# A change to a kernel

A Trainium2 kernel in raw Bass. Each change is traced through the code before it is run; then its result is given, and at the end why.

## The inputs

From the reference program:

~~~python
D_MODEL = 1024
BATCH = 1
SEQ = 512
DEPTH = 1
HEAD_DIM = 64
SB_HEADS = 8
SA_HEADS = 8
SA_KV_HEADS = 2
IDX_HEADS = 8
IDX_DIM = 32
TOPK_MAX = 256
Q_BLOCK = 128
D_FF = 4 * D_MODEL
EPS = 1e-6
SB_W = SB_HEADS * HEAD_DIM
SA_QW = SA_HEADS * HEAD_DIM
SA_KVW = SA_KV_HEADS * HEAD_DIM
IDX_QW = IDX_HEADS * IDX_DIM
SPLIT_SIZES = (SB_W, SB_W, SB_W, SA_QW, SA_KVW, SA_KVW, IDX_QW, IDX_DIM, IDX_HEADS, D_MODEL, D_MODEL)
PROJ_W = SB_W * 3 + SA_QW + 2 * SA_KVW + IDX_QW + IDX_DIM + IDX_HEADS + 2 * D_MODEL
kernel_name = "hybrid_stickbreak_dsa_gated_block"
_drawn_inputs = setup_inputs
def setup_inputs(seed: int = 0) -> dict:
    key = jax.random.key(seed)
    ks = jax.random.split(key, 16)
    L = DEPTH
    def nrm(k, shape, fan_in):
        return jax.random.normal(k, shape, jnp.float32) * (fan_in ** -0.5)
    def gain(k, shape):
        return 1.0 + 0.02 * jax.random.normal(k, shape, jnp.float32)
    return {
        "x": jax.random.normal(ks[0], (BATCH, SEQ, D_MODEL), jnp.float32),
        "norm_mix": gain(ks[1], (L, D_MODEL)),
        "w_in": nrm(ks[2], (L, D_MODEL, PROJ_W), D_MODEL),
        "q_norm_sb": gain(ks[3], (L, HEAD_DIM)),
        "k_norm_sb": gain(ks[4], (L, HEAD_DIM)),
        "q_norm_sa": gain(ks[5], (L, HEAD_DIM)),
        "k_norm_sa": gain(ks[6], (L, HEAD_DIM)),
        "w_branch_sb": nrm(ks[7], (L, SB_W, D_MODEL), SB_W),
        "w_branch_sa": nrm(ks[8], (L, SA_QW, D_MODEL), SA_QW),
        "w_out": nrm(ks[9], (L, D_MODEL, D_MODEL), D_MODEL),
        "norm_mlp": gain(ks[10], (L, D_MODEL)),
        "w_ff1": nrm(ks[11], (L, D_MODEL, D_FF), D_MODEL),
        "w_ff2": nrm(ks[12], (L, D_FF, D_MODEL), D_FF),
    }
def setup_inputs(seed=0):
    import zlib
    import numpy as np
    out = dict(_drawn_inputs(seed))
    spreads = {}
    factors = {'q_norm_sb': 8.0, 'k_norm_sb': 8.0, 'q_norm_sa': 8.0, 'k_norm_sa': 8.0, 'norm_mlp': 3.367}
    for name, (base, spread) in spreads.items():
        noise = np.random.default_rng([zlib.crc32(name.encode()), seed]).standard_normal(out[name].shape)
        drawn = base * np.exp(spread * noise) if base else spread * noise
        out[name] = __import__('jax').numpy.asarray(drawn.astype(out[name].dtype))
    for name, factor in factors.items():
        out[name] = (out[name] * factor).astype(out[name].dtype)
    return out
~~~

## The kernel

This version passes the check below. Parts that the changes do not touch are left out, as marked.

~~~python
from contextlib import ExitStack
import concourse.bass as bass
from concourse import mybir
ALU = mybir.AluOpType
ACT = mybir.ActivationFunctionType
AX = mybir.AxisListType
F32 = mybir.dt.float32
F32R = mybir.dt.float32r
I32 = mybir.dt.int32
BF16 = mybir.dt.bfloat16
P = 128
S = 512
D = 1024
FF = 4 * D
TB = S // P
KD = D // P
HD = 64
SBH = 8
SAH, SAKV = 8, 2
GQ = SAH // SAKV
IXH, IXD = 8, 32
TOPK = min(256, S // 4)
EPS = 1e-6
MASKED = -1e30
TAKEN = -3e38
C_QSB, C_KSB, C_VSB, C_QSA, C_KVI = 0, 512, 1024, 1536, 2048
C_KW = 2560
C_GATE = 2600
RAW, CUT, SLAB = 4, 2, 2048
GROUPS = [C_KVI, C_QSB, C_KSB, C_QSA, C_VSB]
KVI, QSB, KSB, QSA, VSB = range(5)
SL_PROJ = 0
SL_GATE = SL_PROJ + 2 * len(GROUPS)
SL_BR = SL_GATE + 8
SL_OUT = SL_BR + 4
SL_FF = SL_OUT + 4
FG = 4
SL_END = SL_FF + 8 * FG
ZCOL = [0, 512, 1024, 896]
ZW = 1280
WARM = (8, 27)
def block_kernel(nc, x, norm_mix, w_in, q_norm_sb, k_norm_sb, q_norm_sa, k_norm_sa,
                 w_branch_sb, w_branch_sa, w_out, norm_mlp, w_ff1, w_ff2, out):
    ctx = ExitStack()
    with ctx:
        def sb(name, shape, dt, where=ctx):
            return where.enter_context(nc.sbuf_tensor(name, shape, dt))
        def sem(name):
            return ctx.enter_context(nc.semaphore(name))
# ... lines 50 to 103 left out
        def slot(j, n=1):
            return gates[:, j:j + n, :].rearrange("p a b -> p (a b)")
        x_tok = gates[:, 0:8, :].rearrange("p (m a) b -> p m (a b)", m=TB)
        xres = x_tok
        SQ = 8
        def rows_t(u):
            return slot((10 if u < 8 else 12) + u % 2)
# ... lines 111 to 122 left out
        MOFF = [0, 128, 384, 768]
# ... lines 124 to 129 left out
        ps = ctx.enter_context(nc.psum_tensor("ps", [P, 8 * S], F32))
        def bank(j, a=0, b=S):
            return ps[:, j * S + a:j * S + b]
# ... lines 133 to 160 left out
        def rows(w, r0, nk, c0, nc_):
            return w[r0:r0 + nk * P, c0:c0 + nc_].rearrange("(k p) c -> p k c", p=P)
# ... lines 163 to 185 left out
        def slab_arrived(i):
            n = sum(len(slab_source(j)) for j in range(i % RAW, i + 1, RAW))
            return raw_in[i % RAW], 16 * n
# ... lines 189 to 204 left out
        def of_group(at, j, g):
            semaphore, first = at(SL_FF + 8 + j)
            step = at(SL_FF + 16 + j)[1] - first
            return semaphore, step * (g - 1) + first
        def cut_slot(i, part, k, nk):
            w = SLAB // nk
            slab = part[:, i % CUT, :]
            if i == SL_FF:
                slab = cut3_hi if part is cut_hi else cut3_lo
            return slab[:, k * w:(k + 1) * w]
        def act_cut(i, part=0, parts=1):
            if part == 0:
                nc.scalar.wait_ge(*slab_arrived(i))
                if i >= CUT and i != SL_FF:
                    nc.scalar.wait_ge(*slab_used(i - CUT))
            w = SLAB // parts
            cut = nc.scalar.activation(cut_slot(i, cut_hi, part, parts), raw[:, i % RAW, part * w:(part + 1) * w], ACT.Copy)
            if part == parts - 1:
                cut.then_inc(hi_done, 1)
        def act_cut_ff(g, j):
            i = SL_FF + 8 + j
            nc.scalar.wait_ge(*of_group(slab_arrived, j, g))
            nc.scalar.wait_ge(*of_group(lambda n: slab_used(n - CUT), j, g))
            nc.scalar.activation(cut_slot(i, cut_hi, 0, 1), raw[:, i % RAW, :], ACT.Copy).then_inc(hi_done, 1)
        def dve_cut_ff(g, j):
            i = SL_FF + 8 + j
            nc.vector.wait_ge(hi_done, 8 * g + SL_FF + j + 1)
            nc.vector.tensor_tensor(cut_slot(i, cut_lo, 0, 1), raw[:, i % RAW, :], cut_slot(i, cut_hi, 0, 1).bitcast(F32),
                                    ALU.subtract).then_inc(lo_done, 1)
        def dve_cut(i, part=0, parts=1):
            nc.vector.wait_ge(hi_done, i + 1)
            w = SLAB // parts
            cut = nc.vector.tensor_tensor(cut_slot(i, cut_lo, part, parts), raw[:, i % RAW, part * w:(part + 1) * w],
                                          cut_slot(i, cut_hi, part, parts).bitcast(F32), ALU.subtract)
            if part == parts - 1:
                cut.then_inc(lo_done, 1)
        def stationary_weights(i, k, nk, col, dst, rhs_hi, rhs_lo, start, stop):
            w_hi = cut_slot(i, cut_hi, k, nk)[:, col:col + P]
            w_lo = cut_slot(i, cut_lo, k, nk)[:, col:col + P]
            nc.tensor.matmul(dst, w_hi, rhs_hi, start=start, stop=False)
            nc.tensor.matmul(dst, w_hi, rhs_lo, start=False, stop=False)
            return nc.tensor.matmul(dst, w_lo, rhs_hi, start=False, stop=stop)
        def moving_weights(i, k, dst, l_hi, l_lo, start, stop):
            w_hi, w_lo = cut_slot(i, cut_hi, k, 4), cut_slot(i, cut_lo, k, 4)
            nc.tensor.matmul(dst, l_hi, w_hi, start=start, stop=False)
            nc.tensor.matmul(dst, l_hi, w_lo, start=False, stop=False)
            return nc.tensor.matmul(dst, l_lo, w_hi, start=False, stop=stop)
        def sa_head(n):
            r, g = divmod(n % 8, SAKV)
            return GQ * g + r
# ... lines 255 to 257 left out
            def load(i):
                if i >= RAW:
                    sp.wait_ge(lo_done, i - RAW + 1)
                for p0, np_, nk, src in slab_source(i):
                    dst = raw[p0:p0 + np_, i % RAW, :].rearrange("p (k c) -> p k c", k=nk)
                    sp.dma_start(dst, src).then_inc(raw_in[i % RAW], 16)
# ... lines 264 to 312 left out
        def _(pool):
            count = [0]
            def link(ins):
                count[0] += 1
                ins.then_inc(pool_self, 1)
                pool.wait_ge(pool_self, count[0])
# ... lines 319 to 329 left out
            def rows_rsqrt(m):
                pool.wait_ge(row_sq, m + 1)
                link(pool.tensor_scalar(row_ms[:, m:m + 1], row_ss[:, m:m + 1], 1.0 / D, EPS, ALU.mult, ALU.add))
                pool.tensor_tensor(row_r[:, m:m + 1], row_ms[:, m:m + 1], minus_half[:, 0:1],
                                   ALU.pow).then_inc(row_ready, 1)
# ... lines 335 to 337 left out
            for g in range(4):
                nh = 2 if g == KVI else 8
                for m in range(TB):
                    if g == KVI and m == 2:
                        pool.memset(kz_sa[:, :, :], 0.0).then_inc(q_zero, 1)
                    if g == KSB and m != 2:
                        b = (1, 2, None, 3)[m]
                        pool.wait_ge(score_done, 8 * b)
                        diag = topmask[b][:, b * P:(b + 1) * P]
# ... lines 347 to 363 left out
            for n in range(32):
# ... lines 365 to 368 left out
                if n % 8 == 0:
                    if b:
                        pool.wait_ge(mask_ready, b)
                    link(pool.tensor_scalar(bias, dist[:, (3 - b) * P:S], -0.5, None, ALU.mult))
                    pool.tensor_tensor(bias, bias, topmask[b], ALU.add).then_inc(bias_done, 1)
                else:
                    pool.wait_ge(bias_done, n)
                    pool.tensor_scalar(bias, sa_bias[(n - 1) % 4][:, 0:w], 2.0 ** (sa_head(n - 1) - sa_head(n)), None,
                                       ALU.mult).then_inc(bias_done, 1)
            for f in range(8):
# ... lines 379 to 388 left out
        def _(act):
            A = nc.scalar.activation
            def norm_square(m, src, junk):
                A(junk, src, ACT.Square, accum_out=row_ss[:, m:m + 1]).then_inc(row_sq, 1)
            def norm_hi(u, dst):
                m, hf = divmod(u % 8, 2)
                act.wait_ge(nt_gained, u + 1)
                A(dst[:, 4 * hf:4 * hf + 4, m * P:(m + 1) * P],
                  rows_t(u).rearrange("p (a b) -> p a b", a=4), ACT.Copy).then_inc(nt_hi, 1)
# ... lines 398 to 420 left out
            def square(n):
                g, m = divmod(n, TB)
                act.wait_ge(proj_done, n + 1)
                if n >= 1:
                    act.wait_ge(ss_done, n)
                w = P if g == KVI else S
                A(slot(2)[:, 0:w], bank(m, 0, w), ACT.Square).then_inc(sq_done, 1)
# ... lines 428 to 447 left out
            def index_start():
                act.wait_ge(wT_done, 1)
                A(w_tok[:, :, :], bank(7, 0, TB * IXH).rearrange("p (a b) -> p a b", a=TB), ACT.Copy,
                  scale=IXH ** -0.5).then_inc(w_ready, 1)
                act.wait_ge(ix_stacked, 20 * 16)
                A(q_stack[:, 0:4, :], q_in[:, 0:4, :], ACT.Copy).then_inc(ix_ready, 1)
            def index_relus(part):
                for u in range(4 * part, 4 * part + 4):
                    w = (u // 8 + 2) * P
                    act.wait_ge(rel_done, u + 1)
                    if u >= 2:
                        act.wait_ge(score_done, u - 1)
                    A(rel[u % 2][:, 0:w], bank(6 + u % 2, 0, w), ACT.Relu, scale=IXD ** -0.5).then_inc(relu_done, 1)
# ... lines 461 to 486 left out
            def zset(h):
                return ps[:, 3 * (h % 2) * S:3 * (h % 2) * S + ZW]
            def log_part(h):
                act.wait_ge(z_done, h + 1)
                if h >= 2:
                    act.wait_ge(tri_done, h - 1)
                buf = lg[:, h % 2, :]
                A(buf, zset(h), ACT.Abs).then_inc(act_self, 1)
                act.wait_ge(act_self, 2 * h + 1)
                A(buf, buf, ACT.Exp, scale=-1.0).then_inc(act_self, 1)
                act.wait_ge(act_self, 2 * h + 2)
                A(buf, buf, ACT.Ln, bias=1.0).then_inc(ln_done, 1)
            def gate_out(f):
                act.wait_ge(gate_done, f + 1)
                A(gates[:, f, :], bank(7), ACT.Exp, scale=-1.0).then_inc(gate_exp, 1)
            glns = [0]
            def gate_sigmoid(f):
                act.wait_ge(gate_exp, f + 1)
                A(gates[:, f, :], gates[:, f, :], ACT.Ln, bias=1.0).then_inc(gate_ln, 1)
                glns[0] += 1
                act.wait_ge(gate_ln, glns[0])
                A(gates[:, f, :], gates[:, f, :], ACT.Exp, scale=-1.0).then_inc(gsb_ready if f < 8 else gsa_ready, 1)
# ... lines 509 to 541 left out
                if n % 4 == 3 and n >= 7:
                    gate_sigmoid(7 + n // 4)
            act.wait_ge(pv_done, 8)
            act.wait_ge(pt_out, 32)
            act.wait_ge(osb_out, 4)
            for c in range(8):
                if c == 4:
                    act.wait_ge(osa_out, 8)
                A(b_hi[:, c, :], (oT_sb if c < 4 else qT_sa)[:, c % 4, :], ACT.Copy).then_inc(o_hi, 1)
            gate_out(15)
            gate_sigmoid(15)
            act_cut(SL_BR + 1)
            for q in range(4):
                if q < 4:
                    act_cut(SL_BR + 2 + q)
                if q % 2:
                    for j in range(4):
                        f = 4 * (q // 2) + j
                        act.wait_ge(mg_sum, f + 1)
                        A(a_hi[:, f, :], gates[:, f, :], ACT.Copy).then_inc(mg_hi, 1)
            act_cut(SL_OUT + 2)
            act_cut(SL_OUT + 3)
            act_cut(SL_FF)
            for m in range(TB + 1):
                if m < TB:
                    act.wait_ge(wo_out, 4 + m + 1)
                    act.wait_ge(row_sq, TB + m)
                    norm_square(TB + m, xres[:, m, :], slot(14, 2))
                if m >= 1:
                    norm_hi(8 + 2 * (m - 1), b_hi)
                    norm_hi(9 + 2 * (m - 1), b_hi)
            act_cut(SL_FF + 1)
            def ff1_hidden(g, c):
                act.wait_ge(f1_done, 8 * g + c + 1)
                A(ff_relu[c % 2], bank(6 + c % 2), ACT.Relu).then_inc(f1_relu, 1)
                act.wait_ge(f1_sq, 8 * g + c + 1)
                A(a_hi[:, c, :], ff_sq[c % 2], ACT.Copy).then_inc(f1_hi, 1)
            for j in range(6):
                if j < 4:
                    ff1_hidden(0, 2 * j)
                    ff1_hidden(0, 2 * j + 1)
                act_cut(SL_FF + j + 2)
            with act.Fori(1, FG) as g:
                act_cut_ff(g, 0)
                act_cut_ff(g, 1)
                for j in range(6):
                    if j < 4:
                        ff1_hidden(g, 2 * j)
                        ff1_hidden(g, 2 * j + 1)
                    act_cut_ff(g, j + 2)
        @block.vector
        def _(dve):
            count = [0]
            def link(ins):
                count[0] += 1
                ins.then_inc(dve_self, 1)
                dve.wait_ge(dve_self, count[0])
            V = nc.vector
            dve.wait_ge(ident_done, 1)
            dve.wait_ge(const_made, 1)
            V.memset(cold_b[:, :], 0.0)
            V.tensor_copy(const_r[:, :, :], const_f[:, 0:2, :])
            V.tensor_copy(ident_b, ident[:, :])
            V.tensor_copy(mask_b, mask_f).then_inc(const_cut, 1)
            def norm_scale(m, dst, src):
                dve.wait_ge(row_ready, m + 1)
                V.tensor_scalar(dst, src, row_r[:, m:m + 1], None, ALU.mult).then_inc(row_scaled, 1)
            def norm_gain(u, g0):
                hf = u % 2
                dve.wait_ge(nt_done, u + 1)
                if u >= 2:
                    dve.wait_ge(nt_cut, u - 1)
                V.tensor_tensor(rows_t(u).rearrange("p (a b) -> p a b", a=4),
                                bank(4 + u % 2).rearrange("p (a b) -> p a b", a=4),
                                gain[:, g0 + 4 * hf:g0 + 4 * hf + 4].unsqueeze(2).to_broadcast([P, 4, P]),
                                ALU.mult).then_inc(nt_gained, 1)
            def norm_lo(u, hi, lo):
                m, hf = divmod(u % 8, 2)
                at = (slice(None), slice(4 * hf, 4 * hf + 4), slice(m * P, (m + 1) * P))
                dve.wait_ge(nt_hi, u + 1)
                V.tensor_tensor(lo[at], rows_t(u).rearrange("p (a b) -> p a b", a=4), hi[at].bitcast(F32),
                                ALU.subtract).then_inc(nt_cut, 1)
            def norm_block(m, g0, hi, lo):
                for u in (2 * m, 2 * m + 1):
                    norm_gain(u, g0)
                for u in (2 * m, 2 * m + 1):
                    norm_lo(u, hi, lo)
            norm_scale(0, x_tok[:, 0, :], x_tok[:, 0, :])
            dve.wait_ge(gain_ready, 1)
            norm_block(0, 0, a_hi, a_lo)
            for m in range(1, TB):
                norm_scale(m, x_tok[:, m, :], x_tok[:, m, :])
                if m < 3:
                    dve_cut(m - 1)
                if m >= 2:
                    norm_block(m - 1, 0, a_hi, a_lo)
            norm_block(3, 0, a_hi, a_lo)
            dve.wait_ge(kw_hi_done, 1)
            V.tensor_tensor(kw_lo, kw_raw, kw_hi.bitcast(F32), ALU.subtract).then_inc(kw_cut, 1)
            def topk_steps():
                for b in range(1, TB):
                    dve.wait_ge(causal_done, b)
                    for r in range(TOPK // 8):
                        link(V.max(best8[:, :], topmask[b]))
                        link(V.match_replace(out=topmask[b], in_to_replace=best8[:, :], in_values=topmask[b],
                                             imm_value=TAKEN))
                        yield
                    V.tensor_scalar(topmask[b], topmask[b], TAKEN * 0.5, MASKED, ALU.is_gt, ALU.mult).then_inc(mask_ready, 1)
                    yield
            steps = topk_steps()
            def topk(n):
                for _ in range(n):
                    next(steps, None)
            def head_sums(n):
                g, m = divmod(n, TB)
                nh = 2 if g == KVI else 8
                dve.wait_ge(sq_done, n + 1)
                if n >= 2:
                    dve.wait_ge(hr_done, n - 1)
                V.tensor_reduce(head_ss[:, n % 2, 0:nh], slot(2)[:, 0:nh * HD].rearrange("p (h d) -> p h d", d=HD),
                                AX.X, ALU.add).then_inc(ss_done, 1)
            def head_scaled(n):
                g, m = divmod(n, TB)
                nh = 2 if g == KVI else 8
                if n >= 2:
                    dve.wait_ge(tr_done, n - 1)
                dve.wait_ge(hr_done, n + 1)
                r = head_r[:, n % 2, 0:nh]
                if g == KVI:
                    V.tensor_copy(v_sa[:, m, :], bank(m, P, 2 * P))
                    V.tensor_copy(tok[n % 2][:, P:3 * P], bank(m, 2 * P, 4 * P))
                if g == QSA:
                    V.tensor_tensor(tok[n % 2].rearrange("p (r g d) -> p g r d", g=2, d=HD),
                                    bank(m).rearrange("p (g r d) -> p g r d", g=2, d=HD),
                                    r.rearrange("p (g r) -> p g r", g=2).unsqueeze(3).to_broadcast([P, 2, 4, HD]),
                                    ALU.mult).then_inc(proj_out, 1)
                else:
                    V.tensor_tensor(tok[n % 2][:, 0:nh * HD].rearrange("p (h d) -> p h d", d=HD),
                                    bank(m, 0, nh * HD).rearrange("p (h d) -> p h d", d=HD),
                                    r.unsqueeze(2).to_broadcast([P, nh, HD]), ALU.mult).then_inc(proj_out, 1)
            def index_scores(part):
                for u in range(4 * part, 4 * part + 4):
                    b, h = u // 8 + 1, u % 8
                    dve.wait_ge(relu_done, u + 1)
                    src, wgt = rel[u % 2][:, 0:(b + 1) * P], w_tok[:, b, h:h + 1]
                    if h == 0:
                        V.tensor_scalar(topmask[b], src, wgt, None, ALU.mult).then_inc(score_done, 1)
                    else:
                        dve.wait_ge(score_done, u)
                        V.scalar_tensor_tensor(out=topmask[b], in0=src, scalar=wgt, in1=topmask[b],
                                               op0=ALU.mult, op1=ALU.add).then_inc(score_done, 1)
            for g in range(5):
                if g == KVI:
                    head_sums(0)
                    head_scaled(0)
                    head_sums(1)
                    head_scaled(1)
                    head_sums(2)
                if g == QSB:
                    for m in range(TB):
                        dve.wait_ge(qix_hi, m + 1)
                        t = slice(m * P, (m + 1) * P)
                        V.tensor_tensor(q_parts[1][:, :, t], bank(4 + m % 2, P, 3 * P).rearrange("p (a b) -> p a b", a=2),
                                        q_parts[0][:, :, t].bitcast(F32), ALU.subtract).then_inc(tr_out, 1)
                if g == KSB:
                    dve.wait_ge(w_ready, 1)
                    index_scores(0)
                    index_scores(1)
                if g != KSB:
                    dve_cut(2 * g + 2)
                if g < 4:
                    if g == KVI:
                        dve.wait_ge(kix_done, 1)
                        link(V.tensor_copy(k_parts[0][0:IXD, :], bank(6)[0:IXD, :]))
                        V.tensor_tensor(k_parts[1][0:IXD, :], bank(6)[0:IXD, :], k_parts[0][0:IXD, :].bitcast(F32),
                                        ALU.subtract)
                        V.tensor_copy(kw_sb[32:40, :], bank(6)[32:40, :]).then_inc(kix_out, 1)
                    if g == KSB:
                        for m in range(TB):
                            index_scores(2 + m)
                            if m < 3:
                                head_sums(4 * g + m)
                            if m in (1, 2):
                                head_scaled(4 * g + m - 1)
                            if m == 1:
                                dve_cut(2 * g + 2)
                    for m in range(2 if g in (KVI, KSB) else 0, TB):
                        if g in (QSB, QSA) or m == 3:
                            head_sums(4 * g + m)
                        if g == QSB and m == 3:
                            dve.wait_ge(ix_stacked, 20 * 16)
                            V.tensor_copy(k_stack[:, :], k_in)
                            V.tensor_copy(q_stack[:, 4:8, :], q_in[:, 4:8, :]).then_inc(ix_ready, 1)
                        if g >= KSB:
                            topk(1)
                        head_scaled(4 * g + m)
                else:
                    for m in range(TB):
                        dve.wait_ge(proj_done, 16 + m + 1)
                        V.tensor_copy(v_sb[:, m, :], bank(m)).then_inc(proj_out, 1)
                        topk(1)
                dve_cut(2 * g + 3)
                if g in (KSB, QSA):
                    topk(4)
            def zset(h):
                return ps[:, 3 * (h % 2) * S:3 * (h % 2) * S + ZW]
            def softplus(h):
                buf = lg[:, h % 2, :]
                dve.wait_ge(ln_done, h + 1)
                link(V.scalar_tensor_tensor(out=buf, in0=zset(h), scalar=0.0, in1=buf, op0=ALU.max, op1=ALU.add))
                if h >= 1:
                    dve.wait_ge(tri_done, h)
                link(V.tensor_copy(sp_hi[:, :], buf))
                V.tensor_tensor(sp_lo[:, :], buf, sp_hi[:, :].bitcast(F32), ALU.subtract).then_inc(sp_done, 1)
            def sa_values_out(u):
                b, rp = divmod(u, 2)
                dve.wait_ge(pv_done, u + 1)
                V.tensor_copy(qT_sa[:, 2 * rp:2 * rp + 2, b * P:(b + 1) * P],
                              bank(4 + u % 2, 0, 2 * P).rearrange("p (a b) -> p a b", a=2)).then_inc(osa_out, 1)
            def sa_logits(n):
                w, j = (n // 8 + 1) * P, n % 4
                dve.wait_ge(s_done, n + 1)
                dve.wait_ge(bias_done, n + 1)
                dve.wait_ge(tri_done, 7 if n < 2 else 8)
                if n >= 4:
                    dve.wait_ge(pt_done, n - 3)
                V.tensor_tensor_reduce(out=sa_s[j][:, 0:w], in0=bank(n % 2, 0, w), in1=sa_bias[j][:, 0:w],
                                       scale=-1.0, scalar=3.0e38, op0=ALU.add, op1=ALU.min,
                                       accum_out=snmax[:, j:j + 1]).then_inc(smax_done, 1)
            def pair_out(c):
                dve.wait_ge(av_done, c + 1)
                V.tensor_copy(oT_sb[:, c, :], bank(6)).then_inc(osb_out, 1)
            for h in range(SBH):
                softplus(h)
                if h % 2 == 0 and h:
                    dve_cut(SL_GATE + 1 + h // 2)
                topk(2 if h == 0 else 3)
                if h % 2 == 0 and h:
                    pair_out(h // 2 - 1)
            sa_logits(0)
            sa_logits(1)
            for n in range(2, 32 + 2):
                if n == 4:
                    pair_out(3)
                if n < 32:
                    sa_logits(n)
                q = n - 2
                w, j = (q // 8 + 1) * P, q % 4
                dve.wait_ge(p_done, q + 1)
                link(V.reciprocal(rcp_l[:, j:j + 1], sum_p[:, j:j + 1]))
                V.tensor_scalar(sa_s[j][:, 0:w], sa_s[j][:, 0:w], rcp_l[:, j:j + 1], None, ALU.mult).then_inc(pn_done, 1)
                topk(0 if n < 8 else 1 if n < 20 else 60)
                if n % 8 in (5, 6) and n < 32:
                    dve_cut(SL_GATE + 5 + n // 8, n % 8 - 5, 2)
                if n >= 8 and n % 4 == 0:
                    sa_values_out(n // 4 - 2)
            sa_values_out(7)
            for c in range(8):
                dve.wait_ge(o_hi, c + 1)
                V.tensor_tensor(b_lo[:, c, :], (oT_sb if c < 4 else qT_sa)[:, c % 4, :],
                                b_hi[:, c, :].bitcast(F32), ALU.subtract).then_inc(o_cut, 1)
            dve_cut(SL_BR + 1)
            for q in range(4):
                dve_cut(SL_BR + 2 + q)
                dve.wait_ge(*((gsb_ready, 8) if q % 2 == 0 else (gsa_ready, 4 * (q // 2) + 4)))
                for j in range(4):
                    f = 8 * (q % 2) + 4 * (q // 2) + j
                    dve.wait_ge(br_done, 4 * q + j + 1)
                    V.tensor_tensor(gates[:, f, :], bank(4 * (q % 2) + j), gates[:, f, :], ALU.mult).then_inc(br_out, 1)
                if q % 2:
                    for j in range(4):
                        f = 4 * (q // 2) + j
                        dve.wait_ge(mg_hi, f + 1)
                        V.tensor_tensor(a_lo[:, f, :], gates[:, f, :], a_hi[:, f, :].bitcast(F32),
                                        ALU.subtract).then_inc(mg_cut, 1)
            def add_to_x(n, m):
                part = xres[:, m, n * 512:(n + 1) * 512]
                return V.tensor_tensor(part, bank(m), part, ALU.add)
            dve_cut(SL_OUT + 2)
            for m in range(TB):
                dve.wait_ge(x2_in[m], 16)
                dve.wait_ge(wo_done, m + 1)
                add_to_x(0, m).then_inc(wo_out, 1)
            dve_cut(SL_OUT + 3)
            dve_cut(SL_FF)
            for m in range(TB + 1):
                if m < TB:
                    dve.wait_ge(wo_done, 4 + m + 1)
                    add_to_x(1, m).then_inc(wo_out, 1)
                    norm_scale(TB + m, xn2[m % 2], xres[:, m, :])
                if m >= 1:
                    norm_block(TB + m - 1, 8, b_hi, b_lo)
            dve_cut(SL_FF + 1)
            def ff1_square(g, c, first=False):
                dve.wait_ge(f1_relu, 8 * g + c + 1)
                if not first:
                    dve.wait_ge(f1_cut, 8 * g + c - 1)
                V.scalar_tensor_tensor(out=ff_sq[c % 2], in0=bank(6 + c % 2), scalar=0.0, in1=ff_relu[c % 2],
                                       op0=ALU.max, op1=ALU.mult).then_inc(f1_sq, 1)
            def ff2_add(g, n):
                for m in range(TB):
                    dve.wait_ge(f2_done, 8 * g + 4 * n + m + 1)
                    add_to_x(n, m).then_inc(f2_out, 1)
            for j in range(6):
                if j < 4:
                    ff1_square(0, 2 * j, j == 0)
                    ff1_square(0, 2 * j + 1, j == 0)
                if j == 5:
                    ff2_add(0, 0)
                dve_cut(SL_FF + j + 2)
            with dve.Fori(1, FG) as g:
                dve_cut_ff(g, 0)
                ff2_add(g - 1, 1)
                dve_cut_ff(g, 1)
                for j in range(6):
                    if j < 4:
                        ff1_square(g, 2 * j)
                        ff1_square(g, 2 * j + 1)
                    if j == 5:
                        ff2_add(g, 0)
                    dve_cut_ff(g, j + 2)
            ff2_add(FG - 1, 1)
        @block.tensor
        def _(pe):
            T = nc.tensor
            def norm_turn(m, src):
                pe.wait_ge(row_scaled, m + 1)
                for hf in range(2):
                    u = 2 * m + hf
                    if u >= 2:
                        pe.wait_ge(nt_gained, u - 1)
                    for k in range(4):
                        t = T.transpose(bank(4 + u % 2, k * P, (k + 1) * P),
                                        src[:, (4 * hf + k) * P:(4 * hf + k + 1) * P], ident[:, :])
                    t.then_inc(nt_done, 1)
            def keep_warm(n):
                for _ in range(n):
                    T.matmul(bank(6), ident_b, cold_b[:, :], start=True, stop=True)
            pe.wait_ge(const_cut, 1)
            keep_warm(WARM[0])
            pe.wait_ge(ident_done, 1)
            pe.wait_ge(gains_in, 96)
            T.transpose(bank(7, 0, 20), gain_rows[:, :], ident[0:20, 0:20]).then_inc(gain_t, 1)
            def slab_ready(i):
                pe.wait_ge(lo_done, i + 1)
            def project_part(g, half, m, between=None):
                for k in range(4):
                    kk, t = 4 * half + k, slice(m * P, (m + 1) * P)
                    mm = moving_weights(SL_PROJ + 2 * g + half, k, bank(m), a_hi[:, kk, t], a_lo[:, kk, t],
                                        start=(kk == 0), stop=(kk == 7))
                    if between is not None:
                        between(k)
                return mm
            def project(g, half, index=False):
                slab_ready(SL_PROJ + 2 * g + half)
                for m in range(TB):
                    if half == 0:
                        pe.wait_ge(proj_out, 4 * (g - 1) + m + 1)
                    u0 = 4 * (4 * half + m - 2)
                    if index and u0 == 0:
                        pe.wait_ge(ix_ready, 2)
                        pe.wait_ge(w_ready, 1)
                    mm = project_part(g, half, m, (lambda k: index_logits(u0 + k)) if index and u0 >= 0 else None)
                    if half == 1:
                        mm.then_inc(proj_done, 1)
                    elif m == TB - 1:
                        mm.then_inc(half_done, 1)
                    if half == 0:
                        turn(4 * (g - 1) + m)
            def turn(n):
                g, m = divmod(n, TB)
                pe.wait_ge(proj_out, n + 1)
                if n >= 2:
                    pe.wait_ge(tr_out, n - 1)
                for k in range(3 if g == KVI else 4):
                    t = T.transpose(bank(4 + n % 2, k * P, (k + 1) * P), tok[n % 2][:, k * P:(k + 1) * P], ident[:, :])
                t.then_inc(tr_done, 1)
            norm_turn(0, x_tok[:, 0, :])
            keep_warm(WARM[1])
            norm_turn(1, x_tok[:, 1, :])
            for m in range(TB):
                pe.wait_ge(nt_cut, 2 * m + 2)
                if m == 0:
                    slab_ready(0)
                project_part(KVI, 0, m)
                if m == 0:
                    slab_ready(1)
                if m == 1:
                    norm_turn(2, x_tok[:, 2, :])
                project_part(KVI, 1, m).then_inc(proj_done, 1)
                if m == 1:
                    norm_turn(3, x_tok[:, 3, :])
            pe.wait_ge(kw_cut, 1)
            for k in range(KD):
                T.matmul(bank(6)[0:40, :], kw_hi[:, k, :], a_hi[:, k, :], start=(k == 0), stop=False)
                T.matmul(bank(6)[0:40, :], kw_hi[:, k, :], a_lo[:, k, :], start=False, stop=False)
                mm = T.matmul(bank(6)[0:40, :], kw_lo[:, k, :], a_hi[:, k, :], start=False, stop=(k == KD - 1))
            mm.then_inc(kix_done, 1)
            def index_weights():
                pe.wait_ge(kix_out, 1)
                for m in range(TB):
                    t = T.transpose(bank(7, m * IXH, (m + 1) * IXH), kw_sb[32:40, m * P:(m + 1) * P], ident[32:40, 32:40])
                t.then_inc(wT_done, 1)
            def index_logits(u):
                b, h = u // 8 + 1, u % 8
                if u >= 2:
                    pe.wait_ge(relu_done, u - 1)
                T.matmul(bank(6 + u % 2, 0, (b + 1) * P), q_stack[:, h, b * P:(b + 1) * P],
                         k_stack[:, 0:(b + 1) * P], start=True, stop=True).then_inc(rel_done, 1)
            for g in range(1, 5):
                if g == KSB:
                    index_weights()
                project(g, 0, g == KSB)
                project(g, 1, g == KSB)
            def zt(h, i, t0=None):
                t0 = i if t0 is None else t0
                a = 3 * (h % 2) * S + ZCOL[i]
                return ps[:, a + (t0 - i) * P:a + (4 - i) * P]
            def logits(h):
                c = h // 2
                if h >= 2:
                    pe.wait_ge(a_done, h - 1)
                for i in range(4):
                    T.matmul(zt(h, i), kT_sb[:, c, i * P:(i + 1) * P], qz_sb[:, h, i * P:S],
                             start=(i != 3), stop=False, skip_group_check=True)
                    mm = T.matmul(zt(h, i)[:, 0:P], ident_b, mask_b, start=False, stop=False, skip_group_check=True)
                mm.then_inc(z_done, 1)
            def sum_later(h):
                pe.wait_ge(sp_done, h + 1)
                for i in range(4):
                    for j in range(i, 4):
                        a = ZCOL[j]
                        if j == 3:
                            mm = T.matmul(zt(h, i, j), tri_f if i == j else ones_f, lg[:, h % 2, a:a + P],
                                          start=False, stop=True, skip_group_check=True)
                            continue
                        for part in (sp_hi, sp_lo):
                            mm = T.matmul(zt(h, i, j), tri_r if i == j else ones_r, part[:, a:a + (4 - j) * P],
                                          start=False, stop=False, skip_group_check=True)
                mm.then_inc(tri_done, 1)
            def weighted_values(c):
                pe.wait_ge(a_done, 2 * c + 2)
                if c >= 1:
                    pe.wait_ge(osb_out, c)
                for i in range(4):
                    for h in (2 * c, 2 * c + 1):
                        p0 = 64 * (h % 2)
                        mm = T.matmul(bank(6, i * P, S)[p0:p0 + 64, :], v_sb[:, i, h * HD:(h + 1) * HD],
                                      weights[h % 2][:, ZCOL[i]:ZCOL[i] + (4 - i) * P], start=(i == 0), stop=(i == 3),
                                      skip_group_check=True)
                mm.then_inc(av_done, 1)
            def gate(f, k0=0, k1=KD):
                i = SL_GATE + f // 2
                if k0 == 0:
                    slab_ready(i)
                    if f >= 1:
                        pe.wait_ge(gate_exp, f)
                for k in range(k0, k1):
                    mm = stationary_weights(i, k, KD, (f % 2) * P, bank(7), a_hi[:, k, :], a_lo[:, k, :],
                                            start=(k == 0), stop=(k == KD - 1))
                if k1 == KD:
                    mm.then_inc(gate_done, 1)
            def sa_scores(n):
                b = n // 8
                r, g = divmod(n % 8, SAKV)
                if n >= 2:
                    pe.wait_ge(smax_done, n - 1)
                T.matmul(bank(n % 2, 0, (b + 1) * P), qT_sa[:, r, b * P:(b + 1) * P],
                         kz_sa[:, g, 0:(b + 1) * P], start=True, stop=True).then_inc(s_done, 1)
# ... lines 1011 to 1029 left out
            def sa_turn(n):
                b = n // 8
                pe.wait_ge(pn_done, n + 1)
                if n >= 2:
                    pe.wait_ge(pt_out, n - 1)
                for i in range(b + 1):
                    t = T.transpose(bank(2 + n % 2, i * P, (i + 1) * P), sa_s[n % 4][:, i * P:(i + 1) * P], ident[:, :])
                t.then_inc(pt_done, 1)
            def sa_values(u):
                b = u // 2
                pe.wait_ge(pt_out, 4 * u + 4)
                if u >= 2:
                    pe.wait_ge(osa_out, u - 1)
                for i in range(b + 1):
                    for g in range(SAKV):
                        mm = T.matmul(bank(4 + u % 2, 0, 2 * P)[64 * g:64 * g + 64, :], v_sa[:, i, 64 * g:64 * g + 64],
                                      pT[u % 2][:, g, i], start=(i == 0), stop=(i == b))
                mm.then_inc(pv_done, 1)
# ... lines 1048 to 1076 left out
            def out_part(n, half, m):
                for k in range(4):
                    kk, t = 4 * half + k, slice(m * P, (m + 1) * P)
                    if n == 0 and m == 0:
                        pe.wait_ge(mg_cut, kk + 1)
                    mm = moving_weights(SL_OUT + 2 * n + half, k, bank(m), a_hi[:, kk, t], a_lo[:, kk, t],
                                        start=(kk == 0), stop=(kk == 7))
                return mm
# ... lines 1085 to 1103 left out
            def ff1_part(c, t0, t1, slab):
                for k in range(KD):
                    mm = stationary_weights(slab, k, KD, (c % 2) * P,
                                            bank(6 + c % 2, t0, t1), b_hi[:, k, t0:t1], b_lo[:, k, t0:t1],
                                            start=(k == 0), stop=(k == KD - 1))
                return mm
# ... lines 1110 to 1144 left out
_INS = ["x", "norm_mix", "w_in", "q_norm_sb", "k_norm_sb", "q_norm_sa", "k_norm_sa",
        "w_branch_sb", "w_branch_sa", "w_out", "norm_mlp", "w_ff1", "w_ff2"]
_OUTS = [((1, S, D), "float32")]
def kernel(**inputs):
# ... lines 1149 to 1154 left out
    for name in _INS:
        a = _np.ascontiguousarray(inputs[name])
        arrays[f"in_{name}_dram"] = a
        args.append(nc.dram_tensor(f"in_{name}_dram", a.shape, _mybir.dt.from_np(a.dtype), kind="ExternalInput").ap())
    for i, (shape, dtype) in enumerate(_OUTS):
        dt = _mybir.dt.from_np(_np.dtype(dtype))
        args.append(nc.dram_tensor(f"out_{i}_dram", shape, dt, kind="ExternalOutput").ap())
# ... lines 1162 to 1166 left out
~~~

## The check

Each version is built for the chip and then run in the instruction-level simulator with its race detector on. The run must end, and the outputs must be finite and agree with the reference within bounds. A version can fail by a data race, a semaphore race, a deadlock, NaN or inf, wrong values, a read of memory that it has not written, or a refusal by the build. The simulator fills memory that was never written with NaN and refuses most reads of bytes that still belong to an earlier tile.

## Change 1, to the kernel above

~~~diff
--- before.py
+++ after.py
@@ -739,10 +739,10 @@
                     for m in range(TB):
                         dve.wait_ge(proj_done, 16 + m + 1)
                         V.tensor_copy(v_sb[:, m, :], bank(m)).then_inc(proj_out, 1)
-                        topk(1)
+                        topk(2 if m < 3 else 1)
                 dve_cut(2 * g + 3)
                 if g in (KSB, QSA):
-                    topk(4)
+                    topk(6)
             def zset(h):
                 return ps[:, 3 * (h % 2) * S:3 * (h % 2) * S + ZW]
             def softplus(h):
@@ -775,9 +775,10 @@
                 softplus(h)
                 if h % 2 == 0 and h:
                     dve_cut(SL_GATE + 1 + h // 2)
-                topk(2 if h == 0 else 3)
+                topk(2 if h == 0 else 4 if h == 7 else 3)
                 if h % 2 == 0 and h:
                     pair_out(h // 2 - 1)
+            assert next(steps, None) is None
             sa_logits(0)
             sa_logits(1)
             for n in range(2, 32 + 2):
@@ -790,7 +791,6 @@
                 dve.wait_ge(p_done, q + 1)
                 link(V.reciprocal(rcp_l[:, j:j + 1], sum_p[:, j:j + 1]))
                 V.tensor_scalar(sa_s[j][:, 0:w], sa_s[j][:, 0:w], rcp_l[:, j:j + 1], None, ALU.mult).then_inc(pn_done, 1)
-                topk(0 if n < 8 else 1 if n < 20 else 60)
                 if n % 8 in (5, 6) and n < 32:
                     dve_cut(SL_GATE + 5 + n // 8, n % 8 - 5, 2)
                 if n >= 8 and n % 4 == 0:
~~~

### Trace

1. The hunks in order.
 - VSB loop of the vector engine: `topk(1)` becomes `topk(2 if m < 3 else 1)`. It touches `topmask`, `best8`, `dve_self`, `mask_ready`, `causal_done`.
 - After `dve_cut(2 * g + 3)`, for g in (KSB, QSA): `topk(4)` becomes `topk(6)`. Same objects.
 - Head loop: h == 7 takes 4 steps in place of 3. Same objects.
 - After that loop: `assert next(steps, None) is None`, a new call on the generator.
 - Softmax loop: `topk(0 if n < 8 else 1 if n < 20 else 60)` is removed.

2. Length of the generator. `TOPK = min(256, S // 4)` is min(256, 128) = 128, so `range(TOPK // 8)` has 16 rounds. Each round ends in a `yield`. After them comes the `tensor_scalar(...).then_inc(mask_ready, 1)` and one more `yield`. That is 17 steps per b, and b runs 1, 2, 3, so 51 steps. Steps 1–17 serve b=1, 18–34 b=2, 35–51 b=3. The three `mask_ready` increments are in steps 17, 34 and 51.

3. VSB hunk, with the consumption before it. Is an early step starved of `causal_done`? At g=KSB the loop is `range(2, TB)` with `topk(1)`: 2 steps, then `topk(6)`: total 8. At QSA four trips: 12, then `topk(6)`: 18. Step 18 is the first of b=2 and waits for `causal_done` 2. The pool's causal work for b=2 sits at KSB, m=1, behind `pool.wait_ge(score_done, 8 * b)` = 16. The vector engine issued u=0..15 by KSB m=1 (`index_scores(2 + m)` reaches part 3). All 24 scores precede the first `topk(1)`, so no cycle through scores appears in the printed lines; lines 347 to 363 are left out. VSB: 2+2+2+1 = 7, total 25, inside b=2.

4. Ordering of the moved rounds among their neighbours. Each `max` and `match_replace` goes through `link`, which increments `dve_self` and waits for the new count, so `best8` is complete before its reader. The Trainium skill's VectorE page warns that its drain does not make a same-engine read-after-write safe; the `dve.wait_ge(dve_self, count[0])` supplies the wait. The count follows emission order, so moving rounds leaves it consistent. The last `match_replace` of a b is also linked before the final `tensor_scalar`.

5. Head loop. h=0 takes 2: total 27. h=1..6 take 3 each: 30, 33, 36, 39, 42, 45. h=7 takes 4: 49. Step 34 (`mask_ready` 2) falls at h=3, and steps 35 and 36 begin b=3. After the loop 49 of 51 steps have been drawn.

6. The assertion. Does it stop the build, given that two steps remain? `yield` with no value hands back None, and the default of `next(steps, None)` is also None. So the expression is true whether or not the generator is finished. The build goes on. The call has a side effect too: it runs step 50, which is the sixteenth round of b=3 (35 + 15 = 50). Step 51, the `tensor_scalar` with `TAKEN * 0.5`, is not drawn.

7. Removed call. Previously 2+4+4+4+4 = 18 steps were drawn in the projection loop, then 23 in the heads: 41. The softmax loop drew one per trip from n=8, so step 51 came at n=17. That agrees with the passing code finishing b=3. With the call gone, no printed line draws `steps` again: `topk` is the only other drawer, and its remaining calls all precede `sa_logits(0)`. The vector block is printed in full. `mask_ready` therefore ends at 2.

8. Who waits for 3? The pool's loop `for n in range(32)` has, at n % 8 == 0, `if b: pool.wait_ge(mask_ready, b)`. The assignment of b is among lines 365–368, left out, but `sa_scores` and `sa_logits` both use n // 8, and `(3 - b) * P` needs b in 0..3. At n=0 no wait; n=8 needs 1, satisfied by step 17; n=16 needs 2, satisfied by step 34; n=24 needs 3, which no instruction supplies. The pool stops before its bias increment for n=24, leaving `bias_done` at 24.

9. Consequence on the vector engine. `sa_logits(24)` executes `dve.wait_ge(bias_done, n + 1)`, that is 25, and stops. `smax_done` stays at 24. `sa_scores(26)` waits for `smax_done` 25, so the tensor queue halts as well. No missing increment lies beyond another queue's progress: the instruction for step 51 does not exist in the program.

10. Weighing. The earlier rounds keep their links and waits, and the values for b=1 and b=2 are complete. The unsupplied `mask_ready` 3 is certain on every schedule, and it is reached before an output can be compared. The vacuous assertion hides the shortfall of one step from the build. The forecast is a hang at n=24.

Verdict before the run: it deadlocks (chance of passing: 3 in 100).

### Result

The version deadlocked.

~~~text
DeadlockException: Deadlock detected!
simulate(): machine quiescent with 9 timeline(s) still parked — deadlock:
  The program has branches, so an instruction said to be still to come may never run.
  Core 0: PL is stuck at I-443 (TensorScalarPtr, kernel.py:372): mask_ready (Sem151) is 2 and must be >= 3. Everything found on this core that adds to it has run; DVE I-1808 (TensorScalarPtr, kernel.py:649) is the last in program order.
  Core 0: PE is stuck at I-4065 (EventSemaphore, just before kernel.py:1036): pn_done (Sem172) is 22 and must be >= 23. DVE I-2144 (TensorScalarPtr, kernel.py:793) would add 1, but comes 4 instructions after I-2139, where DVE is stuck; 9 more instructions would add to it.
  Core 0: SP is stuck at I-128 (DMACopy, kernel.py:263): lo_done (Sem115) is 18 and must be >= 19. DVE I-2206 (TensorTensor, kernel.py:237) would add 1, but comes 44 instructions after I-2139, where DVE is stuck; 23 more instructions would add to it.
  Core 0: ACT is stuck at I-1053 (Activation, kernel.py:524): smax_done (Sem170) is 24 and must be >= 25. DVE I-5680 (ISA, kernel.py:768) would add 1, but comes 2 instructions after I-2139, where DVE is stuck; 7 more instructions would add to it.
  Core 0: DVE is stuck at I-2139 (EventSemaphore, just before kernel.py:768): bias_done (Sem168) is 24 and must be >= 25. PL I-445 (TensorTensor,
~~~

## Trying a fix

Steps 5 to 8 of the trace already found this fault: 49 draws plus the one inside the assertion make 50 of 51, so line 649 never issues its third increment. Hence `PL` finds `mask_ready` at 2, not 3, and `DVE` finds `bias_done` at 24, not 25. The repair draws 51 steps and makes the assertion real.

~~~diff
--- before.py
+++ after.py
@@ -776,8 +776,8 @@
                 if h % 2 == 0 and h:
                     dve_cut(SL_GATE + 1 + h // 2)
-                topk(2 if h == 0 else 4 if h == 7 else 3)
+                topk(2 if h == 0 else 6 if h == 7 else 3)
                 if h % 2 == 0 and h:
                     pair_out(h // 2 - 1)
-            assert next(steps, None) is None
+            assert next(steps, TOPK) == TOPK
             sa_logits(0)
             sa_logits(1)
~~~

The draws become 25 + 2 + 18 + 6 = 51, so `mask_ready` reaches 3 before `sa_logits(0)` and the assertion then meets an exhausted generator. The two added steps follow `softplus(7)` and keep their links. The remaining risk is that the third mask is ready earlier than in the passing version, with lines 365 to 368 left out. The second mask was already that early, so this risk is small. Chance of passing: 93 in 100.

The patched version passed the check.

The check passes, which confirms that 51 draws before `sa_logits(0)` supply the third `mask_ready`; the patched version was not run on a chip. This cures the fault: the missing instruction is emitted, and the new assertion fails the build while any step is left. No wait is added, and no part of the change is given up. The run alone does not prove each moved draw separately, nor the left-out pool lines.

## Why change 1 failed

The code decides the rule: a wait needs an instruction that raises its semaphore that far. The increment stands in a Python generator, so it exists only if the generator is drawn to its last step. The original kernel was protected by the removed call, which drew step 51 at n = 17. Without that call change 1 draws only 50 steps, so no instruction raises `mask_ready` to 3, and a chip would hang too (not run).

The trace in hindsight. The forecast was right. Steps 2, 5, 6, 7 and 8 decided it and hold. Recounted, the older total of 41 before the softmax loop and its end at n = 17 also hold.

Step 9 gives the wrong cause for the tensor stop: "`sa_scores(26)` waits for `smax_done` 25, so the tensor queue halts as well". The message has PE waiting for `pn_done` 23 at 22, which fits `sa_turn(22)`. The activation engine is the one parked on `smax_done` 25.

Step 8 took b from n // 8 although its assignment is left out. The stop at `mask_ready` 3 with `bias_done` 24 settles that. The result also shows that the left-out pool lines in step 3 did not stop the run earlier, and the patched version ran to its end with them unchanged.

To carry over. When calls that draw work from a Python generator are moved or removed, add up the steps drawn against the steps it yields, the final increment included. Do not take `next(steps, None) is None` as proof of exhaustion when the generator uses a bare `yield`.
